# A change to a kernel

A Trainium2 kernel in Tile. Each change is traced through the code before it is run; then its result is given, and at the end why.

## The inputs

From the reference program:

~~~python
D_MODEL = 2048
BATCH = 1
SEQ = 256
DEPTH = 1
HEAD_DIM = 64
BLOCK_Q = 128
SWA_HEADS = 16
SWA_KV_HEADS = 2
SWA_WINDOW = 128
NSA_HEADS = 16
NSA_KV_HEADS = 2
CMP_BLOCK = 32
CMP_STRIDE = 16
CMP_HIDDEN = 256
SEL_BLOCK = 64
SEL_TOPK = 16
SEL_LOCAL = 2
NSA_WINDOW = 512
REL_BUCKETS = 32
REL_MAX_DIST = 4096
REL_HEADS = SWA_HEADS + NSA_HEADS
MEM_LEN = 256
XA_HEADS = 4
XA_HEAD_DIM = 128
D_FF = 4 * D_MODEL
DN_ALPHA = (2.0 * DEPTH) ** 0.25
DN_BETA = (8.0 * DEPTH) ** -0.25
LN_EPS = 1e-5
NEG_INF = -1e30
FORCE_SCORE = 1e4
SPLIT_SIZES = (SWA_HEADS * HEAD_DIM, SWA_KV_HEADS * HEAD_DIM, SWA_KV_HEADS * HEAD_DIM, NSA_HEADS * HEAD_DIM,
               NSA_KV_HEADS * HEAD_DIM, NSA_KV_HEADS * HEAD_DIM, NSA_KV_HEADS * HEAD_DIM,
               NSA_KV_HEADS * HEAD_DIM, NSA_KV_HEADS * HEAD_DIM, NSA_KV_HEADS * HEAD_DIM,
               3 * NSA_HEADS, 2 * D_MODEL)
kernel_name = "hybrid_swa_sink_nsa_gated_deepnorm"
~~~

The reference program's inputs, by name, type and shape:

~~~text
x: float32 [1, 256, 2048]
mem: float32 [1, 256, 2048]
w_in: float32 [1, 2048, 7216]
attn_sinks: float32 [1, 16]
rel_bias_table: float32 [32, 32]
cmp_pos_k: float32 [1, 32, 64]
cmp_w1_k: float32 [1, 2048, 256]
cmp_w2_k: float32 [1, 256, 64]
cmp_pos_v: float32 [1, 32, 64]
cmp_w1_v: float32 [1, 2048, 256]
cmp_w2_v: float32 [1, 256, 64]
w_branch_swa: float32 [1, 1024, 2048]
w_branch_nsa: float32 [1, 1024, 2048]
w_mix_out: float32 [1, 2048, 2048]
ln1_g: float32 [1, 2048]
ln1_b: float32 [1, 2048]
xa_w_q: float32 [1, 2048, 512]
xa_w_kv: float32 [1, 2048, 1024]
xa_w_o: float32 [1, 512, 2048]
ln2_g: float32 [1, 2048]
ln2_b: float32 [1, 2048]
mlp_w1: float32 [1, 2048, 8192]
mlp_w2: float32 [1, 8192, 2048]
ln3_g: float32 [1, 2048]
ln3_b: float32 [1, 2048]
~~~

## The kernel

This version passes the check below. Parts that the changes do not touch are left out, as marked.

~~~python
import math
from contextlib import ExitStack
import numpy as np
import concourse.bass as bass
import concourse.tile as tile
from concourse import mybir
from concourse._compat import with_exitstack
from concourse.masks import make_identity
F32 = mybir.dt.float32
F32R = mybir.dt.float32r
AF = mybir.ActivationFunctionType
OP = mybir.AluOpType
AX = mybir.AxisListType.X
PSUM = bass.MemoryType.PSUM
P = 128
S = 256
D = 2048
KD = D // P
NEG = -1e30
EPS = 1e-5
ALPHA = 2.0 ** 0.25
GELU_C = math.sqrt(2.0 / math.pi)
COL_QA, COL_KA, COL_VA, COL_QB = 0, 1024, 1152, 1280
COL_KC, COL_KS = 2304, 2560
COL_GA, COL_GB = 3120, 5168
RAW_BUFS = 5
AHEAD = 3
CMP_AT = 7
CHUNK = 1072
SPLIT = 1152
def fp(ap):
    return ap.bitcast(F32)
class Chunk:
    def __init__(self, loads, n, mm, pre=None, with_split=None, post=None, cap=AHEAD, extra=None, parts=None, shift=(0, 0)):
        self.loads, self.n, self.mm = loads, n, mm
        self.pre, self.with_split, self.post, self.cap = pre, with_split, post, cap
        self.extra, self.shift = extra, shift
        self.boost = 0
        self.parts = parts or [((lambda r: r[:, :n]),) * 2]
class Parts:
    def __init__(self, *tiles):
        self.tiles = list(tiles)
    def part(self, i, k0, k1):
        return self.tiles[k0 // 8][:, k0 % 8:(k1 - 1) % 8 + 1, i, :]
    def __call__(self, k):
        t = self.tiles[k // 8][:, k % 8]
        return t[:, 0, :], t[:, 1, :]
class Side:
    def __init__(self):
        self.jobs, self.active, self.locks, self.slots = [], [], set(), 0
    def add(self, gen, label):
        self.active.append([gen, label, next(gen)])
    def job(self, gen, label):
        self.jobs.append((gen, label))
    def phase(self, which):
        if which == "pe":
            self.slots += 1
        if which == "pe" and self.jobs and (self.slots % 2 or self.jobs[0][1] not in ("swa", "nsa")):
            gen, label = self.jobs.pop(0)
            self.add(gen, label)
# ... lines 61 to 67 left out
    def require(self, *labels):
        while any(i[1] in labels for i in self.active) or any(j[1] in labels for j in self.jobs):
            self.phase("ev")
            self.phase("pe")
    def take(self, name):
        while name in self.locks:
            yield "pe"
        self.locks.add(name)
    def give(self, name):
        self.locks.remove(name)
@with_exitstack
def layer(ctx: ExitStack, tc: tile.TileContext, x, mem, w_in, attn_sinks, rel_bias_table,
# ... lines 80 to 87 left out
    const = ctx.enter_context(tc.tile_pool(name="const", bufs=1))
    stream = ctx.enter_context(tc.tile_pool(name="stream", bufs=1))
    big = ctx.enter_context(tc.tile_pool(name="big", bufs=1))
    psum = ctx.enter_context(tc.tile_pool(name="psum", bufs=1, space=PSUM))
    def slot(i, shape, dt, name):
        return big.tile(shape, dt, tag=f"T{i}", name=name)
    def bank(tag, name, shape=(P, 512), bufs=None):
        return psum.tile(list(shape), F32, tag=tag, name=name, bufs=bufs or (4 if tag == "acc" else 1))
    idle = const.tile([P, 2], F32R, name="idle")
    nc.vector.memset(fp(idle), 0.0)
    def keep_warm(n, tag):
        if n:
            ps = bank(tag, "warm")
            for _ in range(n):
                nc.tensor.matmul(ps.rearrange("p (a n) -> p a n", n=2), lhsT=idle[:, 0:1].to_broadcast([P, P]),
                                 rhs=idle.unsqueeze(1).to_broadcast([P, 256, 2]), start=True, stop=True)
    ident = const.tile([P, P], F32, name="ident")
    make_identity(nc, ident)
    ones = const.tile([P, 2], F32, name="ones")
    rowmask, mhalf = ones[:, 0:1], ones[:, 1:2]
    nc.vector.memset(rowmask, 1.0)
    nc.vector.memset(rowmask[0:31], 0.0)
    sinks = const.tile([P, 16], F32, name="sinks")
    nc.vector.memset(mhalf, -0.5)
    stats = const.tile([P, 9, 6], F32, name="stats")
    mv = const.tile([P, 2, 2], F32, name="mv")
    rstd = const.tile([P, 2, 2], F32, name="rstd")
    chunks = []
    evac_first = set()
    def two(ap):
        return ap.rearrange("p (a b) -> p a b", a=2)
    state = {"load": 0, "split": 0}
    raws, hs, ls, consumed = {}, {}, {}, set()
    def emit_load():
        c = state["load"]
        raw = stream.tile([P, CHUNK], F32, tag="raw", name="raw", bufs=RAW_BUFS)
        for j, (dst, src) in enumerate(chunks[c].loads):
            (nc.scalar if c == 0 and 0 < j < 3 else nc.sync).dma_start(out=dst(raw), in_=src)
        raws[c] = raw
        state["load"] += 1
    def emit_loads():
        while state["load"] < len(chunks) and (state["load"] < RAW_BUFS or state["load"] - RAW_BUFS in consumed):
            emit_load()
    def split_tile(t):
        first = state["split"] == 0
        if first and t == "h":
            stream.tile([P, 120], F32, tag="pad0", name="pad0")
        new = stream.tile([P, SPLIT], F32R, tag=t, name=t, bufs=AHEAD + 1)
        if first:
            stream.tile([P, 64 if t == "h" else 320], F32, tag="pad" + t, name="pad" + t)
        return new
# ... lines 139 to 155 left out
    def run_chunks():
        for i, ch in enumerate(chunks):
            if ch.pre:
                ch.pre()
# ... lines 160 to 165 left out
            if ch.post:
                ch.post()
                emit_splits(ahead)
                emit_loads()
            side.phase("pe")
    def row_src(w, k, n0, n):
        return w[k * P:(k + 1) * P, n0:n0 + n]
    def mm_x(acc, xh, xl, h, l, cols, first, last, ends=None):
# ... lines 174 to 180 left out
        for s in range(2):
            for lhs, rhs in ((xh, h), (xh, l), (xl, h)):
                for b, (c0, c1) in enumerate(cols):
                    nc.tensor.matmul(acc[s, b], lhsT=lhs(s), rhs=rhs[:, c0:c1], start=False,
                                     stop=lhs is xl and (s, b) == ends)
    def mm_w(acc, xh, xl, h, l, first, last, opens=None, closes=None, cols=None):
        for t, a in enumerate(acc):
            c0 = cols[t] if cols else t * P
            c = slice(c0, c0 + P)
            nc.tensor.matmul(a, lhsT=h[:, c], rhs=xh, start=first and (t % 2 == 0 if opens is None else t in opens),
                             stop=False)
            nc.tensor.matmul(a, lhsT=h[:, c], rhs=xl, start=False, stop=False)
            nc.tensor.matmul(a, lhsT=l[:, c], rhs=xh, start=False,
                             stop=last and (t % 2 == 1 if closes is None else t in closes))
    def block_x(w, kt, n0, n, lhs, evac, tags=("acc",) * 4, pre=None, pres=None, with_split=None, rows_last=0, extra=(),
# ... lines 196 to 201 left out
        for k0 in range(0, kt, a_k):
            def mm(h, l, k0=k0):
                if k0 == 0:
                    tiles = [bank(tags[j], "acc") for j in range(2 * nb)]
                    box["acc"] = {(s, b): tiles[s * nb + b][:, :bw] for s in range(2) for b in range(nb)}
                if rows_last and k0 >= kt - rows_last:
# ... lines 208 to 212 left out
                    if k0 == kt - 1:
                        if halves and rows_last < kt:
                            evac.add(1, nb - 1, box["acc"][1, nb - 1])
                        for s in range(2):
                            for b in range(nb):
                                if halves and (s, b) == (1, nb - 1):
                                    for i, tag in enumerate(halves):
                                        a = bank(tag, "acc")[:, :bw // 2]
                                        mm_rows(held, s, b, a, i * bw // 2)
                                        evac.half(s, b, a, i, rows_last == kt)
# ... lines 223 to 232 left out
            def mm_rows(held, s, b, a=None, c0=0):
                first = 0 if a is None else held[0][0]
                a = box["acc"][s, b] if a is None else a
                c0 += b * bw
                for k, h, l in held:
                    xh, xl = (t[:, s * P:(s + 1) * P] for t in lhs(k))
                    h, l = (t[:, c0:c0 + a.shape[1]] for t in (h, l))
                    nc.tensor.matmul(a, lhsT=xh, rhs=h, start=k == first, stop=False)
                    nc.tensor.matmul(a, lhsT=xh, rhs=l, start=False, stop=False)
                    nc.tensor.matmul(a, lhsT=xl, rhs=h, start=False, stop=k == kt - 1)
            def post():
                evac({(s, b): box["acc"][s, b] for s in range(2) for b in range(nb)})
# ... lines 245 to 254 left out
    def block_w(w, n0, n, rhs, evac, tags=("acc",) * 4, pre=None, kt=KD):
# ... lines 256 to 258 left out
        for k0 in range(0, kt, a_k):
            def mm(h, l, k0=k0):
                if k0 == 0:
                    tiles = [bank(tags[j], "acc") for j in range((nt + 1) // 2)]
                    box["t"] = tiles
                    box["acc"] = [tiles[t // 2][:, (t % 2) * S:(t % 2 + 1) * S] for t in range(nt)]
                for a in range(a_k):
                    k = k0 + a
                    xh, xl = rhs(k)
                    mm_w(box["acc"], xh, xl, h[:, a * n:(a + 1) * n], l[:, a * n:(a + 1) * n], k == 0, k == kt - 1)
            def post():
                evac(box["t"])
            if a_k == 1:
                loads = [(lambda r: r[:, :n], row_src(w, k0, n0, n))]
            else:
                loads = [(lambda r: r[:, :1024].rearrange("p (a n) -> p a n", a=a_k),
                          w[k0 * P:(k0 + a_k) * P, n0:n0 + n].rearrange("(a p) n -> p a n", p=P))]
            chunks.append(Chunk(loads, 1024, mm, pre=pre if k0 == 0 else None, shift=(16, 112),
                                post=post if k0 + a_k == kt else None))
    flip = {"n": 0}
    def copy_any(out_, in_, scale=None):
        flip["n"] ^= 1
        if flip["n"]:
            if scale is None:
                nc.scalar.copy(out_, in_)
            else:
                nc.scalar.mul(out_, in_, scale)
        else:
            if scale is None:
                nc.vector.tensor_copy(out_, in_)
            else:
                nc.vector.tensor_scalar(out_, in_, scale, None, op0=OP.mult)
    def hilo(h_ap, l_ap, src, scale=None):
        if scale is None:
            nc.scalar.copy(h_ap, src)
            nc.vector.tensor_sub(l_ap, src, fp(h_ap))
        else:
            nc.scalar.mul(h_ap, src, scale)
            nc.vector.scalar_tensor_tensor(l_ap, src, scale, fp(h_ap), op0=OP.mult, op1=OP.subtract)
    def transpose_pairs(src, parts, pairs, tag):
        for m in pairs:
            if tag == "mi":
                yield from side.take(tag)
            ps = bank(tag, "tr")
            for k in range(2):
                for s in range(2):
                    c = (2 * m + k) * P
                    nc.tensor.transpose(ps[:, (2 * k + s) * P:(2 * k + s + 1) * P], src[:, s, c:c + P], ident)
            yield "ev"
            hilo(parts.part(0, 2 * m, 2 * m + 2), parts.part(1, 2 * m, 2 * m + 2), ps.rearrange("p (k s) -> p k s", k=2))
            if tag == "mi":
                side.give(tag)
            yield "pe"
    pa_cm = tc.tile_pool(name="pa", bufs=1, reuse_waits="tile")
    pa = pa_cm.__enter__()
    xraw = slot(5, [P, 2, D], F32, "xraw")
    def parts_tile(i, name):
        return slot(i, [P, KD // 2, 2, S], F32R, name)
    xk = Parts(parts_tile(0, "xt0"), parts_tile(1, "xt1"))
    def x_cols(c0, c1):
        return xraw[:, :, c0:c1], x[:, c0:c1].rearrange("(s p) n -> p s n", p=P)
    nc.sync.dma_start(out=x_cols(0, P)[0], in_=x_cols(0, P)[1])
    early = slot(3, [P, 4096], F32, "early")
    kraw = early[:, :768].rearrange("p (i s) -> p i s", i=3)
    oneh, umsk, usb = (early[:32, 768 + 384 * i:1152 + 384 * i] for i in range(3))
    posd = [early[:32, 1920 + P * i:2048 + P * i] for i in range(2)]
    w2k = early[:, 2944:3200].rearrange("p (k n) -> p k n", k=2)
    hr = early[:, 3200:3712].rearrange("p (k g h c) -> p k g h c", k=2, g=2, h=4)
    w2v = early[:, 3712:3840].rearrange("p (k n) -> p k n", k=2)
    ht = early[:, 3840:3904].rearrange("p (t c) -> p t c", t=2)
    post = early[:, 3904:3968].rearrange("p (i c) -> p i c", i=2)
    tab = early[:32, 3968:4000]
    sel = early[:, 4000:4032]
    nc.gpsimd.memset(hr, 0.0)
    udram = tc.dram_tile([32, 384], F32, name="udram")
    memd = tc.dram_tile([P, KD, 8, 32], F32, name="memd")
    tbias = {}
    def load_bias(u):
        t = pa.tile([P, 4, S], F32, tag="tbias", name="tbias", bufs=2)
        ud = udram
        nc.gpsimd.dma_start(out=t, in_=bass.AP(tensor=ud.tensor, offset=ud.offset + 4 * u * 384,
                                               ap=[[1, P], [384, 4], [1, S]]))
        tbias[u] = t
    def small_start():
        for _ in range(8):
            yield "pe"
        yield from side.take("mi")
        ps = bank("mi", "ups")
        nc.tensor.matmul(ps[:32, :384], lhsT=tab, rhs=oneh, start=True, stop=True)
        for i in range(2):
            nc.tensor.transpose(ps[:, 384 + 32 * i:416 + 32 * i], posd[i], ident[:32, :32])
        yield "ev"
        nc.vector.tensor_add(usb, ps[:32, :384], umsk)
        nc.vector.tensor_copy(post, ps[:, 384:448].rearrange("p (i j) -> p i j", i=2))
        side.give("mi")
        nc.gpsimd.dma_start(out=udram, in_=usb)
        yield "pe"
        yield "ev"
        load_bias(0)
        load_bias(1)
    vs = pa.tile([P, 2, 3, 2, P], F32R, name="vs")
    kah = pa.tile([P, 2, S], F32R, name="kah")
    kal = pa.tile([P, 2, S], F32R, name="kal")
    ksh = pa.tile([P, 2, 512], F32R, name="ksh")
    ksl = pa.tile([P, 2, 512], F32R, name="ksl")
    blk = slot(2, [P, 2, KD, 32], F32, "blk")
    bst = slot(4, [P, KD, P], F32R, "bst")
    for i in range(4):
        nc.gpsimd.tensor_copy(sel[32 * i:32 * i + 32], ident[32 * i:32 * i + 32, 32 * i:32 * i + 32])
    nc.gpsimd.memset(blk, 0.0)
    hid = {}
    vcs = pa.tile([P, 2, P], F32R, name="vcs")
    bdh = pa.tile([P, 4, P], F32R, name="bdh")
    bdl = pa.tile([P, 4, P], F32R, name="bdl")
    gt = pa.tile([P, 2, 48], F32, name="gt")
    kc = pa.tile([P, 2, 2, 16], F32R, name="kc")
    nc.gpsimd.memset(fp(bdh), 0.0)
    nc.gpsimd.memset(fp(bdl), 0.0)
    small = {5: [(tab, rel_bias_table), (oneh, onehot), (umsk, umask)],
             6: [(t, pos[0].unsqueeze(1).to_broadcast([32, 2, 64])) for t, pos in zip(posd, (cmp_pos_k, cmp_pos_v))]
             + [(sinks, attn_sinks[0:1, :].to_broadcast([P, 16]))],
             7: [(w2k[:, :, j * 64:(j + 1) * 64], cmp_w2_k[0].rearrange("(k p) d -> p k d", p=P)) for j in range(2)]
             + [(w2v, cmp_w2_v[0].rearrange("(k p) d -> p k d", p=P))]}
    def kv_loads(k):
        rows = w_in[k * P:(k + 1) * P]
        own = [(lambda r: r[:, 128:944], rows[:, COL_KC:COL_KC + 816]),
               (lambda r: r[:, 0:128], rows[:, COL_KA:COL_KA + 128]),
               (lambda r: r[:, 944:1072], rows[:, COL_VA:COL_VA + 128])]
        pieces = {1: (1,), 2: (2,), 3: (3,), 4: (4,), 6: (5,), 8: (6,), 10: (7,)}.get(k, ())
        more = [x_cols(S * m, S * m + S) for m in pieces] + small.get(k, []) if k else [x_cols(P, S)]
        more = [(lambda r, t=t: t, src) for t, src in more]
        return own + more
    KEYS = (464, 496)
    def kv_parts(k):
        def raw(r, b0, n, v):
            return r[:, 128:896].rearrange("p (b v n) -> p b v n", v=2, n=P)[:, b0:b0 + n, v]
        def at(c0, n, b=None):
            def ap(t):
                return t[:, c0:c0 + n * P].rearrange("p (b n) -> p b n", n=P) if b else t[:, c0:c0 + n]
            return ap
        def keys(c0, n, b=None):
            return tuple(at(k0 + c0, n, b) for k0 in KEYS)
        vals = [(lambda r: raw(r, 1, 2, 1), at(0, 2, True)), (lambda r: r[:, 896:1072], at(256, 176))]
        ks = [(lambda r: r[:, 0:128], *keys(0, 128)), (lambda r: raw(r, 0, 3, 0), *keys(128, 3, True)),
              (lambda r: raw(r, 0, 1, 1), *keys(512, 1, True))]
        return vals + ks
    cbox = {}
    def stacks():
        for i, (kh, kl, c0) in enumerate(((kah, kal, 0), (ksh, ksl, 0), (ksh, ksl, S))):
            for g in range(2):
                src = kraw[64 * g:64 * g + 64, i, :]
# ... lines 410 to 419 left out
    def compress_blocks():
        cps = cbox["c"]
        for i in range(2):
            v = cps[:, i * S:(i + 1) * S].rearrange("p (c j t) -> p t j c", j=8, t=2)
            pv = post[:, i, :].rearrange("p (j t) -> p t j", t=2)
            for g in range(2):
# ... lines 426 to 432 left out
                yield "ev"
            hilo(bst[:, :, 64 * i:64 * i + 32], bst[:, :, 64 * i + 32:64 * i + 64], blk[:, i])
            yield "ev"
    def evac_c(acc):
        for t in range(2):
            for b, c0, n in ((0, 0, 2), (2, 304, 1)):
                v = acc[f"x{t}"][:, c0:c0 + n * P].rearrange("p (b g d) -> p b g d", b=n, g=2)
                hilo(vs[:, t, b:b + n, :, 0:64], vs[:, t, b:b + n, :, 64:128], v)
            nc.scalar.activation(gt[:, t], acc[f"x{t}"][:, 256:304], AF.Tanh, scale=0.5)
        nc.scalar.copy(kraw[:, 2, :], acc["w1"][:, :S])
        nc.vector.tensor_copy(kraw[:, 0:2, :], two(acc["w0"]))
        def first():
            yield "ev"
            yield from compress_blocks()
        def second():
            yield "ev"
            yield from stacks()
        side.add(first(), "cblk")
        side.add(second(), "stacks")
    def x_tile(k):
        ps = bank("pt", "xtr")
        for s in range(2):
            nc.tensor.transpose(ps[:, s * P:(s + 1) * P], xraw[:, s, k * P:(k + 1) * P], ident)
        hilo(xk.part(0, k, k + 1), xk.part(1, k, k + 1), ps[:, :S].unsqueeze(1))
    def make_c():
        for k in range(KD):
            def mm(h, l, k=k):
                if k == 0:
                    cbox["acc"] = [bank("acc", "acc") for _ in range(4)]
                    cbox["c"] = bank("o", "acc")
                a = cbox["acc"]
                xh, xl = xk(k)
# ... lines 465 to 478 left out
            def post():
                a = cbox["acc"]
                evac_c({"x0": a[0][:, :432], "x1": a[1][:, :432], "w0": a[2], "w1": a[3]})
            chunks.append(Chunk(kv_loads(k), 1072, mm, post=post if k == KD - 1 else None, parts=kv_parts(k)))
    def make_cmp():
        def chunk(i, k0):
            def mm(h, l):
                if i == 0 and k0 == 0:
                    hid["ps"] = bank("lg", "hid")
                o = hid["ps"][:, i * S:(i + 1) * S]
                for a in range(4):
                    k = k0 + a
                    for part in (h, l):
                        nc.tensor.matmul(o, lhsT=bst[:, k, :], rhs=part[:, a * S:(a + 1) * S],
                                         start=k == 0 and part is h, stop=k == KD - 1 and part is l)
# ... lines 494 to 499 left out
    def compress():
# ... lines 501 to 503 left out
        nc.vector.tensor_copy(hs_[:, S:], hid["ps"][:, S:])
        yield "pe"
        yield from side.take("mi")
        ps = [bank("mi", "hidt"), bank("pt", "hidt")]
        for i in range(2):
            r = slice(64 * i, 64 * i + 64)
# ... lines 510 to 519 left out
        nc.vector.tensor_mul(hq, hq, hx)
        yield "pe"
        yield "ev0"
        nc.scalar.activation(hq, hq, AF.Tanh, scale=GELU_C)
        nc.vector.scalar_tensor_tensor(ht.rearrange("p t c -> p (t c)"), hq[:, :64], 1.0, hx[:, :64], op0=OP.add,
                                       op1=OP.mult)
        nc.vector.scalar_tensor_tensor(hx[:, 64:], hq[:, 64:], 1.0, hx[:, 64:], op0=OP.add, op1=OP.mult)
        nc.vector.tensor_copy(hr.rearrange("p k g h c -> p (k g) h c")[:, :, :, 0:16],
                              hx[:, 64:].rearrange("p (a c) -> p a c", c=16).unsqueeze(2).to_broadcast([P, 4, 4, 16]))
        for _ in range(3):
            yield "pe"
        yield from side.take("mi")
        ps = bank("mi", "kvc")
        for t in range(2):
            nc.tensor.matmul(ps[:, :32], lhsT=w2k[:, t, :], rhs=ht[:, t, :], start=t == 0, stop=t == 1)
        for g in range(2):
            for t in range(2):
                nc.tensor.matmul(ps[:, 64 + 64 * g:128 + 64 * g],
                                 lhsT=hr[:, t, g].rearrange("p h c -> p (h c)"), rhs=w2v[:, t, :],
                                 start=t == 0, stop=t == 1)
        yield "ev"
        side.give("mi")
        hilo(kc[:, :, 0, :], kc[:, :, 1, :], two(ps[:, :32]), 0.0625)
        hilo(vcs[:, :, 0:64], vcs[:, :, 64:128], two(ps[:, 64:192]), 0.5)
    qraw = {}
    def evac_q(i, j, tiles):
        if j == 0:
            qraw[i] = slot(5 - i, [P, 8, S], F32, f"qraw{i}")
        for b, t in enumerate(tiles):
            copy_any(qraw[i][:, 4 * j + 2 * b:4 * j + 2 * b + 2, :], two(t))
        return qraw[i]
    def stack_q(qs, raw):
        for b in range(4):
            for e in range(2):
                if qs is qs_b:
                    yield "ev1"
                elif e == 0:
                    yield "ev"
                src = raw[64 * e:64 * e + 64, 2 * b:2 * b + 2, :]
                h_ap = qs[64 * e:64 * e + 64, 4 * b + e:4 * b + e + 3:2, :]
                l_ap = qs[64 * (1 - e):64 * (1 - e) + 64, 4 * b + e:4 * b + e + 3:2, :]
                nc.scalar.copy(h_ap, src)
                nc.vector.tensor_sub(l_ap, src, fp(h_ap))
    qs_a = qs_b = None
    yt = {}
    class Unit:
        pass
    def unit(u):
        n = Unit()
        n.u, n.nsa, n.g, n.h0 = u, u >= 4, (u % 4) // 2, 4 * (u % 4)
        n.qs = qs_b if n.nsa else qs_a
        n.o = {}
        return n
    def o_bank(n, s):
        n.o[s] = bank(("mi", "o")[s], "o")
        return n.o[s]
    def softmax_job(n, s, qk, regions, order, pv, gate=None, sink=None, first=False, stop=False, done=False, last=False):
        yield "pe"
        lg = bank("lg", "lg")
        for c, w, h, rh, rl in qk:
            o = lg[:, c:c + w]
            if len(rh.shape) == 3:
                o = two(o)
            q = n.qs[:, n.h0 + h, s * P:(s + 1) * P]
            nc.tensor.matmul(o, lhsT=q, rhs=rh, start=True, stop=False)
            nc.tensor.matmul(o, lhsT=q, rhs=rl, start=False, stop=True)
        yield "ev"
        nr = len(regions)
        st = pa.tile([P, 4, 4], F32, tag="st", name="st", bufs=5)
        mx, nm, sm, es = (st[:, i, :nr] for i in range(4))
        p = pa.tile([P, 512], F32, tag="p", name="p", bufs=4)
        for i, (c, w, h) in enumerate(regions):
            nc.vector.tensor_tensor_reduce(p[:, c:c + w], lg[:, c:c + w], tbias[n.u][:, h, :w][:, ::-1], 1.0, -3e38,
                                           OP.add, OP.max, mx[:, i:i + 1])
        if last and n.u + 2 < 8:
            load_bias(n.u + 2)
        if sink:
            sk = sinks[:, n.h0 + sink[0]:n.h0 + sink[1]]
            nc.vector.tensor_max(mx, mx, sk)
        nc.vector.tensor_scalar(nm, mx, -1.0, None, op0=OP.mult)
        if sink:
            nc.vector.tensor_add(es, sk, nm)
        yield "ev0"
        for i, (c, w, h) in enumerate(regions):
            nc.scalar.activation(p[:, c:c + w], p[:, c:c + w], AF.Exp, bias=nm[:, i:i + 1], accum_out=sm[:, i:i + 1])
        if sink:
            nc.scalar.activation(es, es, AF.Exp)
        yield "ev0"
        if sink:
            nc.vector.tensor_add(sm, sm, es)
        nc.vector.reciprocal(sm, sm)
        if gate is not None:
            smv = two(sm) if len(gate.shape) == 3 else sm
            nc.vector.tensor_mul(smv, smv, gate)
        pr = p.rearrange("p (r w) -> p r w", r=nr)
        nc.gpsimd.tensor_mul(pr, pr, sm.unsqueeze(2).to_broadcast([P, nr, 512 // nr]))
        yield "pe"
        pt = bank("pt", "pt")
        for i, b in enumerate(order):
            nc.tensor.transpose(pt[:, i * P:(i + 1) * P], p[:, b * P:(b + 1) * P], ident)
        yield "ev"
        pth = pa.tile([P, 512], F32R, tag="pth", name="pth", bufs=2)
        ptl = pa.tile([P, 512], F32R, tag="ptl", name="ptl", bufs=2)
        hilo(pth, ptl, pt)
        yield "pe"
        o = o_bank(n, s) if first else n.o[s]
        for i, (c, w, v, oc) in enumerate(pv):
            nc.tensor.matmul(o[:, oc:oc + w], lhsT=v, rhs=pth[:, c:c + w], start=first and i == 0, stop=False)
            nc.tensor.matmul(o[:, oc:oc + w], lhsT=v, rhs=ptl[:, c:c + w], start=False, stop=stop and i == len(pv) - 1)
        if done:
            yield "ev"
            name = "b" if n.nsa else "a"
            if name not in yt:
                t = slot(2 if n.nsa else 5, [P, 2, 8, S], F32R, "yt")
                yt[name] = (t[:, 0], t[:, 1])
            yl = pa.tile([64, 512], F32, tag="yl", name="yl", bufs=1)
            y = pa.tile([P, 2, P], F32, tag="y", name="y", bufs=1)
            nc.scalar.copy(yl, o[64:128, :])
            yield "ev1"
            for e in range(2):
                a, b = (t.rearrange("p (k e q) -> p e k q", k=2, e=2)[:, e] for t in (o[0:64, :], yl))
                nc.vector.tensor_add(y[64 * e:64 * e + 64], a, b)
            yield "ev1"
            k0 = 2 * (n.u % 4)
            th, tl = yt[name]
            hilo(th[:, k0:k0 + 2, s * P:(s + 1) * P], tl[:, k0:k0 + 2, s * P:(s + 1) * P], y)
    def swa_unit(u):
        n = unit(u)
        g = n.g
        for hp in range(2):
            hh = (2 * hp, 2 * hp + 1)
            side.job(softmax_job(
                n, 1, [(i * S, S, h, kah[:, g, :], kal[:, g, :]) for i, h in enumerate(hh)],
                [(i * S, S, h) for i, h in enumerate(hh)], (0, 2, 1, 3),
                [(t * S, S, vs[:, t, 2, g, :], hp * S) for t in range(2)],
                sink=(2 * hp, 2 * hp + 2), first=hp == 0, stop=hp == 1, done=hp == 1), "swa")
        side.job(softmax_job(
            n, 0, [(h * P, P, h, kah[:, g, :P], kal[:, g, :P]) for h in range(4)],
            [(h * P, P, h) for h in range(4)], range(4), [(0, 512, vs[:, 0, 2, g, :], 0)],
            sink=(0, 4), first=True, stop=True, done=True, last=True), "swa")
    def cmp_job(n):
        yield "pe"
        g = n.g
        lg = bank("lg", "lgc")
        for s in range(2):
            for h in range(4):
                nc.tensor.matmul(lg[:, (4 * s + h) * 32:(4 * s + h + 1) * 32], lhsT=n.qs[:, n.h0 + h, s * P:(s + 1) * P],
                                 rhs=kc[:, g].rearrange("p a c -> p (a c)"), start=True, stop=True)
        yield "ev"
        p = pa.tile([P, 2, 4, 32], F32, tag="pc", name="pc", bufs=1)
        nc.gpsimd.memset(p, NEG)
        lv = lg[:, :S].rearrange("p (s h a c) -> p a s h c", s=2, h=4, a=2)
        t = tbias[n.u]
        for s, w in ((0, 7), (1, 15)):
            d = p[:, s, :, 0:w]
            nc.vector.tensor_add(d, lv[:, 1, s, :, 0:w], t[:, :, 0:16 * w:16][:, :, ::-1])
            nc.vector.tensor_add(d, lv[:, 0, s, :, 0:w], d)
        pv = p.rearrange("p s h c -> p (s h) c")
        cm = pa.tile([P, 3, 8], F32, tag="cm", name="cm", bufs=1)
        nc.vector.reduce_max(cm[:, 0], pv, axis=AX)
        nc.vector.tensor_sub(pv, pv, cm[:, 0].unsqueeze(2).to_broadcast([P, 8, 32]))
        yield "ev0"
        pf = p.rearrange("p s h c -> p (s h c)")
        nc.scalar.activation(pf, pf, AF.Exp)
        yield "ev0"
        nc.vector.reduce_sum(cm[:, 1], pv, axis=AX)
        nc.vector.reciprocal(cm[:, 1], cm[:, 1])
        nc.vector.tensor_mul(cm[:, 1].rearrange("p (s h) -> p s h", s=2), cm[:, 1].rearrange("p (s h) -> p s h", s=2),
                             gt.rearrange("p s (h j) -> p j s h", j=3)[:, 0, :, n.h0:n.h0 + 4])
        nc.vector.tensor_mul(cm[:, 1, 0:4], cm[:, 1, 0:4], rowmask.to_broadcast([P, 4]))
        nc.gpsimd.tensor_mul(pv, pv, cm[:, 1].unsqueeze(2).to_broadcast([P, 8, 32]))
        yield "pe"
        pt = bank("pt", "ptc")
        for s in range(2):
            nc.tensor.transpose(pt[:, s * P:(s + 1) * P], pf[:, P * s:P * s + P], ident)
        yield "ev"
        ptt = pa.tile([P, 512], F32, tag="p", name="ptt", bufs=4)
        nc.scalar.copy(ptt[:, :S], pt[:, :S])
        for s in (1, 0):
            yield "evb"
            for h in range(4):
                r = slice(32 * h, 32 * h + 32)
                hilo(bdh[r, h, :], bdl[r, h, :], ptt[r, s * P:(s + 1) * P])
            yield "pe"
            o = o_bank(n, s)
            for part in (bdh, bdl):
                nc.tensor.matmul(o, lhsT=vcs[:, g, :], rhs=part.rearrange("p h q -> p (h q)"), start=part is bdh,
                                 stop=False)
    def nsa_unit(u):
        n = unit(u)
        g = n.g
        side.job(cmp_job(n), "nsa")
        for b in range(2):
            for hp in range(2):
                hh = (2 * hp, 2 * hp + 1)
                cols = slice(b * S, b * S + S)
                side.job(softmax_job(
                    n, 1, [(i * S, S, h, ksh[:, g, cols], ksl[:, g, cols]) for i, h in enumerate(hh)],
                    [(i * S, S, h) for i, h in enumerate(hh)], (0, 2, 1, 3),
                    [(t * S, S, vs[:, t, b, g, :], hp * S) for t in range(2)],
                    gate=gt[:, 1].rearrange("p (h j) -> p j h", j=3)[:, 1 + b, n.h0 + 2 * hp:n.h0 + 2 * hp + 2],
                    stop=b == 1 and hp == 1, done=b == 1 and hp == 1), "nsa")
        def rk(t):
            return two(t[:, g, :])[:, :, :P]
        for hp in range(2):
            hh = (2 * hp, 2 * hp + 1)
            side.job(softmax_job(
                n, 0, [(i * S, S, h, rk(ksh), rk(ksl)) for i, h in enumerate(hh)],
                [((2 * i + b) * P, P, h) for i, h in enumerate(hh) for b in range(2)], (0, 2, 1, 3),
                [(b * S, S, vs[:, 0, b, g, :], hp * S) for b in range(2)],
                gate=gt[:, 0].rearrange("p (h j) -> p h j", j=3)[:, n.h0 + 2 * hp:n.h0 + 2 * hp + 2, 1:3],
                stop=hp == 1, done=hp == 1, last=hp == 1), "nsa")
    def evac_qa(tiles):
        raw = evac_q(0, 1, tiles)
        def begin():
            nonlocal qs_a
            qs_a = slot(2, [P, 16, S], F32R, "qs_a")
            yield from stack_q(qs_a, raw)
            yield "pe"
            yield "pe"
            for u in range(4):
                swa_unit(u)
        side.add(begin(), "swa")
    def evac_qb(tiles):
        raw = evac_q(1, 1, tiles)
        def begin():
            nonlocal qs_b
            qs_b = slot(3, [P, 16, S], F32R, "qs_b")
            yield from stack_q(qs_b, raw)
            yield "ev"
            for u in range(4, 8):
                nsa_unit(u)
        side.add(begin(), "nsa")
        side.add(place_blocks(), "blocks")
    make_c()
    evac_first.add(len(chunks) - 1)
    block_w(w_in, COL_QA, 512, xk, lambda tiles: evac_q(0, 0, tiles), tags=("lg", "pt"))
    block_w(w_in, COL_QA + 512, 512, xk, evac_qa)
    for i, ch in enumerate(make_cmp()):
        chunks.insert(KD + CMP_AT + 1 + 2 * i, ch)
    block_w(w_in, COL_QB, 512, xk, lambda tiles: evac_q(1, 0, tiles), pre=lambda: side.require("stacks"))
    block_w(w_in, COL_QB + 512, 512, xk, evac_qb)
    evac_first.add(len(chunks) - 1)
    def merged():
        if "m" not in box:
            box["m"] = slot(4, [P, KD, S], F32, "merged")
        return box["m"]
    def pairs_of(n0, tiles):
        return [(slice(n0 // P + 2 * b, n0 // P + 2 * b + 2), two(t)) for b, t in enumerate(tiles)]
    def evac_ga(n0):
        def evac(tiles):
            m = merged()
            for j, t in pairs_of(n0, tiles):
                nc.scalar.activation(m[:, j], t, AF.Tanh, scale=0.5)
        return evac
    def evac_ba(n0):
        def evac(tiles):
            m = merged()
            for j, t in pairs_of(n0, tiles):
                nc.vector.scalar_tensor_tensor(m[:, j], m[:, j], 1.0, t, op0=OP.add, op1=OP.mult)
        return evac
    def load_rows(dst, src):
        for c in range(0, D, 512):
            yield "ev"
            nc.sync.dma_start(out=dst[:, :, c:c + 512], in_=src[:, c:c + 512].rearrange("(s p) n -> p s n", p=P))
    def place_blocks():
        for k in range(KD):
            for a in range(4):
                yield "ev"
                c = k * P + 32 * a
                nc.sync.dma_start(out=memd[32 * a:32 * a + 32, k], in_=mem[:, c:c + 32].rearrange("(b j) i -> j b i", j=32))
    def load_blocks():
        for k in range(0, KD, 4):
            yield "ev"
            nc.sync.dma_start(out=box["memraw"][:, k:k + 4].rearrange("p k (b i) -> p k b i", i=32), in_=memd[:, k:k + 4])
    def swap_pools():
        side.require("swa", "nsa", "stacks")
        pa_cm.__exit__(None, None, None)
        box["pbcm"] = tc.tile_pool(name="pb", bufs=1, reuse_waits="tile")
        pb = box["pb"] = box["pbcm"].__enter__()
        side.require("blocks")
        box["memraw"] = pb.tile([P, KD, S], F32, tag="memraw", name="memraw")
        side.add(load_blocks(), "memload")
    def evac_gb(n0):
        def evac(tiles):
            if not n0:
                box["tb"] = slot(5, [P, KD, S], F32, "tb")
            for j, t in pairs_of(n0, tiles):
                nc.scalar.activation(box["tb"][:, j], t, AF.Tanh, scale=0.5)
        return evac
    def evac_bb(n0):
        def evac(tiles):
# ... lines 812 to 818 left out
            def g():
                yield "ev"
                box["mt"].tiles.append(parts_tile(5 if n0 else 3, f"mt{n0}"))
                for j in range(n0 // P, n0 // P + 8, 2):
                    hilo(box["mt"].part(0, j, j + 2), box["mt"].part(1, j, j + 2), m[:, j:j + 2])
                    yield "ev"
            side.add(g(), f"mt{n0}")
        return evac
    def yk(name):
        return lambda k: (yt[name][0][:, k, :], yt[name][1][:, k, :])
# ... lines 829 to 839 left out
    def bload(dst, src):
        nc.gpsimd.dma_start(out=dst, in_=src[0:1, :].to_broadcast([P, D]))
    def begin_mix():
# ... lines 843 to 846 left out
        box["kt"] = pb.tile([P, 4, S], F32, name="kt")
        box["v"] = pb.tile([P, 2, 512], F32, name="v")
        box["qt"] = pb.tile([P, 4, S], F32, name="qt")
        box["oth"] = pb.tile([P, 4, S], F32R, name="oth")
        box["otl"] = pb.tile([P, 4, S], F32R, name="otl")
        def memt():
            for _ in range(6):
                yield "pe"
            me.tiles.append(parts_tile(4, "met0"))
            side.require("mt1024")
# ... lines 857 to 859 left out
            for k in range(0, KD + 2, 2):
                if k:
                    hilo(me.part(0, k - 2, k), me.part(1, k - 2, k), two(t[k - 2]))
                if k < KD:
                    t[k] = box["pb"].tile([P, 512], F32, tag="xp", name="memt", bufs=3)
# ... lines 865 to 867 left out
    def evac_res(n0, scale, after=None, between=None, eps=EPS):
# ... lines 869 to 884 left out
        def add(s, b, a):
            v = box["res"][:, s, n0 + 512 * b:n0 + 512 * (b + 1)]
            nc.vector.scalar_tensor_tensor(v, v, scale, a, op0=OP.mult, op1=OP.add)
        def half(s, b, a, i, whole):
            c = n0 + 512 * b + 256 * i
            v = box["res"][:, s, c:c + 256]
            nc.vector.scalar_tensor_tensor(v, v, scale if whole else 1.0, a, op0=OP.mult, op1=OP.add)
            nc.vector.bn_stats(stats[:, 4 * s + c // 512 + i, :], v)
            if i:
                after(s, c // 512, 5)
        evac.add, evac.half = add, half
        return evac
    def norm_stats(s, n=4):
        nc.vector.bn_aggr(mv[:, s, :], stats[:, 4 * s:4 * s + n])
        nc.gpsimd.tensor_tensor(rstd[:, s, 0:1], mv[:, s, 1:2], mhalf, OP.pow)
    def norm_shift(s):
        nc.vector.scalar_tensor_tensor(rstd[:, s, 1:2], mv[:, s, 0:1], -1.0, rstd[:, s, 0:1], op0=OP.mult, op1=OP.mult)
    def norm_a(s, c0, w, add=None, mul=None):
        v = box["res"][:, s, c0:c0 + w]
        gb = box["gb"]
        nc.scalar.activation(v, v, AF.Identity, scale=rstd[:, s, 0:1], bias=rstd[:, s, 1:2])
        (mul or nc.vector).tensor_mul(v, v, gb[:, 0, c0:c0 + w])
        (add or nc.vector).tensor_add(v, v, gb[:, 1, c0:c0 + w])
    def norm_early(s, c0, w):
        v = box["res"][:, s, c0:c0 + w]
        nc.vector.scalar_tensor_tensor(v, v, mv[:, s, 0:1], box["gb"][:, 0, c0:c0 + w], op0=OP.subtract, op1=OP.mult)
    def norm_late(s, c0, w):
        v = box["res"][:, s, c0:c0 + w]
        nc.vector.scalar_tensor_tensor(v, v, rstd[:, s, 0:1], box["gb"][:, 1, c0:c0 + w], op0=OP.mult, op1=OP.add)
    def norm_t(ss, c0, w, tag):
        ps = bank(tag, "ntr")
        for i, s in enumerate(ss):
            for k in range(w // P):
                nc.tensor.transpose(ps[:, i * w + k * P:i * w + (k + 1) * P], box["res"][:, s, c0 + k * P:c0 + (k + 1) * P],
                                    ident)
        return ps
    def norm_c(ss, c0, w, ps):
        k0, k1 = c0 // P, (c0 + w) // P
        for i, s in enumerate(ss):
            rows = slice(s * P, (s + 1) * P)
            hilo(hk.part(0, k0, k1)[:, :, rows], hk.part(1, k0, k1)[:, :, rows],
                 ps[:, i * w:(i + 1) * w].rearrange("p (k s) -> p k s", s=P))
    def norm_rest(items, tags):
        yield "pe"
        for j, (ss, c, w) in enumerate(items):
            ps = norm_t(ss, c, w, tags[j % len(tags)])
            yield "ev"
            norm_c(ss, c, w, ps)
            if j + 2 < len(items):
                for s in items[j + 2][0]:
                    norm_a(s, *items[j + 2][1:])
            yield "pe"
    def mk(k):
        return box["mt"](k)
    def after_mix(s, b):
# ... lines 940 to 945 left out
        def g():
            yield "ev"
            items = [((s,), 512 * c, 512) for c in range(4) for s in range(2)]
            norm_a(0, 0, 512)
            yield "ev"
            norm_a(1, 0, 512)
            yield "ev"
            yield "ev"
            yield from norm_rest(items, ("lg", "pt"))
        side.add(g(), "ln1")
    def mix_pre():
        side.require("mt1024")
    def mix_half():
        side.require("memt")
        box["gb"] = slot(1, [P, 2, D], F32, "gb1")
        bload(box["gb"][:, 0], ln1_g)
        bload(box["gb"][:, 1], ln1_b)
    block_x(w_mix_out[0], KD, 0, 1024, mk, evac_res(0, 2 * ALPHA, eps=4 * EPS), pre=begin_mix)
    evac_first.add(len(chunks) - 1)
    chunks[-8].pre = mix_pre
    block_x(w_mix_out[0], KD, 1024, 1024, mk, evac_res(1024, 2 * ALPHA, after_mix), tags=("lg", "pt", "o", "mi"),
            pre=mix_half)
    def evac_t(name, scale):
        def evac(tiles):
            for b, t in enumerate(tiles):
                copy_any(box[name][:, 2 * b:2 * b + 2, :], two(t), scale)
            if name == "qt":
                for h in range(4):
                    side.job(xa_job(h), f"xa{h}")
        return evac
    def evac_v(n0):
        def evac(acc):
            for (s, b), a in acc.items():
                nc.scalar.copy(box["v"][:, s, n0:n0 + a.shape[1]], a)
        return evac
    def xa_job(h):
        pb = box["pb"]
        yield "pe"
        lg = bank("lg", "xlg")
        for s in range(2):
            nc.tensor.matmul(lg[:, s * S:(s + 1) * S], lhsT=box["qt"][:, h, s * P:(s + 1) * P], rhs=box["kt"][:, h, :],
                             start=True, stop=True)
        yield "ev"
        st = pb.tile([P, 3, 2], F32, tag="xst", name="xst", bufs=4)
        p = pb.tile([P, 2, S], F32, tag="xp", name="xp", bufs=3)
        nc.vector.reduce_max(st[:, 0], two(lg), axis=AX)
        nc.vector.tensor_scalar(st[:, 1], st[:, 0], -1.0, None, op0=OP.mult)
        for s in range(2):
            nc.scalar.activation(p[:, s], lg[:, s * S:(s + 1) * S], AF.Exp, bias=st[:, 1, s:s + 1],
                                 accum_out=st[:, 2, s:s + 1])
        nc.vector.reciprocal(st[:, 2], st[:, 2])
        for s in range(2):
            nc.vector.tensor_scalar(p[:, s], p[:, s], st[:, 2, s:s + 1], None, op0=OP.mult)
        yield "pe"
        pt = bank("pt", "xpt")
        for s in range(2):
            for m in range(2):
                nc.tensor.transpose(pt[:, (2 * m + s) * P:(2 * m + s + 1) * P], p[:, s, m * P:(m + 1) * P], ident)
        yield "ev"
        ptt = pb.tile([P, 2, S], F32, tag="xptt", name="xptt", bufs=4)
        copy_any(ptt, two(pt))
        if h == 2:
            yield "pe"
            yield "ev"
        yield "pe"
        o = bank("mi" if h == 3 else "o", "xo")
        for m in range(2):
            nc.tensor.matmul(o[:, :S], lhsT=box["v"][:, m, h * P:(h + 1) * P], rhs=ptt[:, m, :], start=m == 0, stop=m == 1)
        yield "ev"
        hilo(box["oth"][:, h, :], box["otl"][:, h, :], o[:, :S])
    def kspare(j):
        if j == 0:
            box["kspare"] = box["pb"].tile([P, 4, 1024], F32R, tag="memraw", name="kspare")
        return box["kspare"][:, 2 * j], box["kspare"][:, 2 * j + 1]
    c0 = len(chunks)
    block_w(xa_w_kv[0], 0, 512, me, evac_t("kt", None))
    for j in range(2):
        chunks[c0 + j].extra = lambda j=j: kspare(j)
    for i, b in enumerate((1, 2, 2, 1)):
        chunks[c0 - 2 + i].boost = b
    block_x(xa_w_kv[0], KD, 512, 256, me, evac_v(0))
    block_w(xa_w_q[0], 0, 512, hk, evac_t("qt", 128 ** -0.5), pre=lambda: side.require("ln1"))
    block_x(xa_w_kv[0], KD, 768, 256, me, evac_v(256))
    def pre_wo():
        side.require("xa0")
        box["gb"] = slot(1, [P, 2, D], F32, "gb2")
        bload(box["gb"][:, 0], ln2_g)
        bload(box["gb"][:, 1], ln2_b)
    def after_wo(s, b, n=4):
# ... lines 1035 to 1040 left out
        keep_warm(8, "mi")
        norm_c((0,), 0, 256, norm_t((0,), 0, 256, "lg"))
        norm_late(1, 0, 256)
        keep_warm(3, "mi")
        ps = norm_t((1,), 0, 256, "pt")
        keep_warm(2, "mi")
        norm_early(1, 256, 256)
# ... lines 1048 to 1051 left out
        def g():
            yield "ev"
            norm_a(0, 512, 512)
            items = [((0, 1), 256, 256)]
            for c in range(512, D, 512):
                items += [((0,), c, 512), ((1,), c, 512)]
            yield from norm_rest(items, ("lg", "pt"))
        side.add(g(), "ln2")
        box["pbcm"].__exit__(None, None, None)
        box["pccm"] = tc.tile_pool(name="pc", bufs=1, reuse_waits="tile")
        box["pc"] = box["pccm"].__enter__()
    def between_wo(s, b):
        if (s, b) == (1, 2):
            norm_shift(0)
            norm_a(0, 0, 256, add=nc.gpsimd, mul=nc.gpsimd)
    def mlp_tiles(f):
        if f == 0:
            side.require("ln2")
            box["a"] = [slot(1, [P, KD, S], F32, "a0"), slot(3, [P, KD, S], F32, "a1"),
                        slot(5, [P, KD, S], F32, "a2"), box["pc"].tile([P, KD, S], F32, name="a3")]
    def ok(k):
        return box["oth"][:, k, :], box["otl"][:, k, :]
    block_x(xa_w_o[0], 4, 0, 1024, ok, evac_res(0, ALPHA),
            pres=[pre_wo] + [lambda h=h: side.require(f"xa{h}") for h in range(1, 4)])
    def spare(j):
        if j == 0:
            box["spare"] = box["pb"].tile([P, 4, 1024], F32R, tag="memraw", name="spare")
        return box["spare"][:, 2 * j], box["spare"][:, 2 * j + 1]
    block_x(xa_w_o[0], 4, 1024, 1024, ok, evac_res(1024, ALPHA, after_wo, between_wo), rows_last=4,
            extra=[lambda j=j: spare(j) for j in range(2)], halves=("acc", "o"))
    def evac_a(f):
        def evac(tiles):
            mlp_tiles(f)
            for b, t in enumerate(tiles):
                r = box["pc"].tile([P, 512], F32, tag="relu", name="relu", bufs=2)
                nc.scalar.activation(r, t, AF.Relu)
                k = 8 * f + 2 * b
                nc.vector.tensor_mul(box["a"][k // KD][:, k % KD:k % KD + 2, :], two(t), two(r))
        return evac
    alt = ("lg", "pt", "o", "mi")
    for f in range(8):
        block_w(mlp_w1[0], 1024 * f, 1024, hk, evac_a(f), tags=alt if f % 2 else ("acc",) * 4)
    ahl = {}
    def split_a(k0, n):
        for k in range(k0, k0 + n):
            h = box["pc"].tile([P, S], F32R, tag="ah", name="ah", bufs=7)
            l = box["pc"].tile([P, S], F32R, tag="al", name="al", bufs=7)
            src = box["a"][k // KD][:, k % KD, :]
            nc.scalar.copy(h, src)
            nc.vector.tensor_sub(l, src, fp(h))
            ahl[k] = (h, l)
    def load_gb3():
        box["gb"] = slot(2, [P, 2, D], F32, "gb3")
        bload(box["gb"][:, 0], ln3_g)
        bload(box["gb"][:, 1], ln3_b)
    def store(s, c0, w):
        nc.sync.dma_start(out=out[s * P:(s + 1) * P, c0:c0 + w], in_=box["res"][:, s, c0:c0 + w])
    def finish(s, b, n=4):
        if b == 3:
# ... lines 1111 to 1125 left out
    block_x(mlp_w2[0], 64, 1024, 1024, lambda k: ahl[k], evac_res(1024, ALPHA, finish), tags=alt, with_split=split_a, halves=("acc", "acc"),
            rows_last=6, extra=[lambda: [box["pc"].tile([P, 1024], F32R, tag=f"{t}x", name=f"{t}x", bufs=2)
                                         for t in "hl"]] * 2)
    emit_loads()
    def x_side():
        yield "pe"
        for m in range(1, 8):
            if m > 2:
                yield "pe"
            ps = bank("lg" if m % 2 else "pt", "xtr")
            for k in range(2):
                for s in range(2):
                    c = (2 * m + k) * P
                    nc.tensor.transpose(ps[:, (2 * k + s) * P:(2 * k + s + 1) * P], xraw[:, s, c:c + P], ident)
            yield "ev"
            hilo(xk.part(0, 2 * m, 2 * m + 2), xk.part(1, 2 * m, 2 * m + 2), ps.rearrange("p (k s) -> p k s", k=2))
            yield "pe"
    keep_warm(7, "mi")
    x_tile(0)
# ... lines 1145 to 1149 left out
_INS = ["x", "mem", "w_in", "attn_sinks", "rel_bias_table", "cmp_pos_k", "cmp_w1_k", "cmp_w2_k", "cmp_pos_v",
        "cmp_w1_v", "cmp_w2_v", "w_branch_swa", "w_branch_nsa", "w_mix_out", "ln1_g", "ln1_b", "xa_w_q", "xa_w_kv",
        "xa_w_o", "ln2_g", "ln2_b", "mlp_w1", "mlp_w2", "ln3_g", "ln3_b"]
_BUCKET_STARTS = (16, 23, 32, 46, 64, 91, 128, 182)
def _shape_constants():
    dist = np.arange(384) - 127
    onehot = np.zeros((32, 384), np.float32)
    for i, d in enumerate(dist):
        if 0 <= d < S:
            onehot[d if d < 16 else 15 + sum(d >= s for s in _BUCKET_STARTS), i] = 1.0
    umask = np.zeros((32, 384), np.float32)
    umask[:, dist < 0] = NEG
    umask[:16, dist >= 128] = NEG
    return {"onehot": onehot, "umask": umask}
def kernel(**inputs):
# ... lines 1165 to 1169 left out
    for name, a in inputs.items():
        a = np.ascontiguousarray(a)
        arrays[f"in_{name}_dram"] = a
        args.append(nc.dram_tensor(f"in_{name}_dram", a.shape, mybir.dt.from_np(a.dtype), kind="ExternalInput").ap())
    args.append(nc.dram_tensor("out_0_dram", (1, S, D), F32, kind="ExternalOutput").ap())
# ... lines 1175 to 1179 left out
~~~

## The check

Each version is built for the chip and then run in the instruction-level simulator with its race detector on. The run must end, and the outputs must be finite and agree with the reference within bounds. A version can fail by a data race, a semaphore race, a deadlock, NaN or inf, wrong values, a read of memory that it has not written, or a refusal by the build. The simulator fills memory that was never written with NaN and refuses most reads of bytes that still belong to an earlier tile. Tile gives a tile its slot at its first write; tiles of one tag take their slots in the order in which the code first writes them, while other ready work may be reordered; a deadlock over slots is found when the kernel is built.

## Change 1, to the kernel above

~~~diff
--- before.py
+++ after.py
@@ -332,6 +332,8 @@
     nc.gpsimd.memset(hr, 0.0)
     udram = tc.dram_tile([32, 384], F32, name="udram")
     memd = tc.dram_tile([P, KD, 8, 32], F32, name="memd")
+    pdram = [tc.dram_tile([16, 32, 4, 32], F32, name=f"pdram{i}") for i in range(4)]
+    box2 = {"n": 0}
     tbias = {}
     def load_bias(u):
         t = pa.tile([P, 4, S], F32, tag="tbias", name="tbias", bufs=2)
@@ -614,13 +616,24 @@
         pr = p.rearrange("p (r w) -> p r w", r=nr)
         nc.gpsimd.tensor_mul(pr, pr, sm.unsqueeze(2).to_broadcast([P, nr, 512 // nr]))
         yield "pe"
-        pt = bank("pt", "pt")
-        for i, b in enumerate(order):
-            nc.tensor.transpose(pt[:, i * P:(i + 1) * P], p[:, b * P:(b + 1) * P], ident)
+        pd = pdram[box2["n"] % 4]
+        box2["n"] += 1
+        for i in range(4):
+            nc.sync.dma_start(out=pd[:, :, i].rearrange("a r c -> r a c"),
+                              in_=p[32 * i:32 * i + 32, :].rearrange("r (a c) -> r a c", c=32))
+        yield "pe"
+        pm = pa.tile([P, 512], F32, tag="pm", name="pm", bufs=1)
+        nc.sync.dma_start(out=pm.rearrange("p (b n) -> p b n", b=4),
+                          in_=pd.rearrange("(b j) r i c -> (j r) b (i c)", b=4))
+        yield "pe"
         yield "ev"
+        pt = pa.tile([P, 512], F32, tag="p", name="pt", bufs=4)
+        nc.vector.transpose(pt, pm)
+        if order[1] == 2:
+            pt = pt.rearrange("p (a b n) -> p b a n", a=2, b=2)
         pth = pa.tile([P, 512], F32R, tag="pth", name="pth", bufs=2)
         ptl = pa.tile([P, 512], F32R, tag="ptl", name="ptl", bufs=2)
-        hilo(pth, ptl, pt)
+        hilo(*[t.rearrange("p (b a n) -> p b a n", a=2, b=2) if order[1] == 2 else t for t in (pth, ptl)], pt)
         yield "pe"
         o = o_bank(n, s) if first else n.o[s]
         for i, (c, w, v, oc) in enumerate(pv):
~~~

### Trace

1. Hunks, in order.
   - Setup: four DRAM tiles `pdram0..3` of shape [16,32,4,32], 65,536 elements each, and the counter `box2`.
   - `softmax_job`: the PSUM tile `pt` (tag "pt") and its four TensorE transposes go. Four stores p→`pd` on the sync queue come in, then a load into the new SBUF tag "pm" ([P,512], bufs=1), then a VectorE transpose into a second tile of tag "p" (bufs=4). Two more `yield "pe"` appear.
   - `hilo` now takes SBUF input, with permuted 4-D views when `order[1] == 2`.

2. Does the store address the right elements? `pd[:, :, i].rearrange("a r c -> r a c")` is [32,16,32], and so is `p[32*i:32*i+32]` split with c=32. So pd[a,r,i,c] = p[32i+r, 32a+c]. For i=0 partitions 0..31 are written out, for i=2 64..95, for i=3 96..127. All 65,536 elements of `pd` are written before the load, and the partition sits in dim 0 of the SBUF side.

3. Does the load match? In "(b j) r i c -> (j r) b (i c)" with b=4, j has stride 32·4·32 = 4096 and r has stride 128. Since 32·128 = 4096, (j r) merges into 128 rows of stride 128. (i c) merges into 128 contiguous elements, and b has stride 16384. Both sides are [128,4,128], giving pm[32j+r, 128b+32i+c] = p[32i+r, 128b+32j+c].

4. Does the VectorE transpose finish the job? The Trainium skill (VectorE page) says this transpose works on independent 32×32 blocks, SBUF to SBUF. Block (j, b, i) swaps r and c, so pt[32j+c, 128b+32i+r] = p[32i+r, 128b+32j+c]. With k=32j+c and q=32i+r, pt[k,128b+q] = p[q,128b+k], which is the full 128×128 transpose of block b at place b. The 32-block limit is met by the DRAM shuffle.

5. Is the order (0,2,1,3) kept? The source view "p (a b n) -> p b a n" takes block 2a+b, and the target view "p (b a n)" places it at 2b+a. Place 1 (b=0,a=1) gets block 2, place 2 (b=1,a=0) gets block 1, and places 0 and 3 are unchanged. For `range(4)`, `order[1]` is 1 and nothing is permuted. This equals the removed loop.

6. Operands: `nc.scalar.copy(h_ap, src)` and `nc.vector.tensor_sub(l_ap, src, fp(h_ap))` get [128,2,2,128] views, all starting at partition 0, so the two SBUF inputs of the subtraction share a quadrant. GpSimd touches no PSUM here. The TensorE transposes that left carried only their own waits, and the tag "pt" bank keeps its other users.

7. Can DRAM reuse race? Job 0 and job 4 share `pdram0`. These are tiles like `udram` and `memd`, and Tile orders the store of job 4 after the load of job 0 through the tile's access history. The DMA page warns that one queue does not order two DMAs; here a tracked dependence gives the semaphore wait. No unordered pair is found.

8. Can tag "p" deadlock? Each softmax job now first-writes two tiles of it. A job's `p` has the four stores as its last readers, emitted before its `pt`, and those stores need neither "pm" nor another "p" slot. `pt` is written and read within one step. A cycle would need a store waiting on `pd` of a job four back whose load waits on "pm", itself waiting on a "p" slot. With swa and nsa jobs popped only at odd slots, about three jobs lie between a `p` and its `pt`. `phase` is partly left out, so the count is approximate, but no cycle appears.

9. Do the two extra `pe` steps cross `o` banks? `cmp_job` has no extra steps. It first-writes the "o" bank at its third `pe` and the "mi" bank at its fourth. The preceding unit's last softmax job, popped two slots earlier, does its PV at its fifth `pe`, which comes one slot before the new unit's "o" write, and where the old unit is an nsa unit its s=1 work is four slots older. For "mi", each unit holds its own `n.o`, and the old tile's last read, two `ev` phases after its PV, is emitted before the new first write. Order closes it.

10. Does the new 2,048-byte "pm" fit per partition?
   - `big`: six slots of 16,384 = 98,304.
   - `stream`: raw 5·4,288 = 21,440; h and l 4·4,608 each = 36,864; pads 480+256+1,280 = 2,016. Total 60,320.
   - `const`: 8+512+8+64+216+16+16 = 840.
   - `pa` before: tbias 8,192; vs 6,144; kah and kal 4,096; ksh and ksl 8,192; vcs 1,024; bdh and bdl 4,096; gt 384; kc 256; st 320; p 8,192; pth and ptl 8,192; yl 2,048; y 1,024; pc 1,024; cm 96. Total 53,280.
   
   Sum before: 98,304+60,320+840+53,280 = 212,744. The SBUF page gives 224 KiB less 16 KiB of descriptor scratch, about 208 KiB (212,992 bytes). The passing kernel has 248 bytes left.

11. After the change `pa` is 55,328 and the sum 214,792, which is 1,800 bytes over. Does anything give space back? The removed `pt` was in PSUM, and the new `pt` shares tag "p" at the same size. Nothing in SBUF shrinks. `pb` and `pc` open only after `pa` closes, so they neither add nor help. `compress` is partly left out; any further tile there could only raise the sum.

12. Which term is soft? The three pad tiles are never written. Without their 2,016 bytes the sum would be 212,776, about at the limit. Their position in `split_tile`, around the first h and l tiles, only has an effect if they reserve space in the pool. The sum with pads is therefore the likelier one, though not certain.

13. Weighing: the arithmetic of the new transpose, the permutation, the DRAM ordering and the slots all close. The one open fault is space, which is met at the build before any instruction runs. The forecast is that the build refuses the kernel because "pm" does not fit in `pa`; if the pads cost nothing, the version might pass.

Verdict before the run: the build refuses it (chance of passing: 36 in 100).

### Result

The version was refused by the build.

~~~text
ValueError: Not enough space for pool "pa" with 54.03125 kb per partition, max_allocated=0 in MemoryType.SB. There was 52.03125 kb per partition left
  Pool allocated at kernel.py:313
  line 1189, in kernel: layer(tc, *args)
~~~

## Trying a fix

Steps 10 to 12 found this fault. The message's 52.03125 kb left is the old `pa` total of 53,280 bytes, and 54.03125 kb is step 11's 55,328. The gap is exactly `pm`'s 2,048 bytes, a slot that an existing equal-sized one, `yl`'s, can supply.

~~~diff
--- before.py
+++ after.py
@@ -623,5 +623,5 @@
                               in_=p[32 * i:32 * i + 32, :].rearrange("r (a c) -> r a c", c=32))
         yield "pe"
-        pm = pa.tile([P, 512], F32, tag="pm", name="pm", bufs=1)
+        pm = pa.tile([P, 512], F32, tag="yl", name="pm", bufs=1)
         nc.sync.dma_start(out=pm.rearrange("p (b n) -> p b n", b=4),
                           in_=pd.rearrange("(b j) r i c -> (j r) b (i c)", b=4))
~~~

`pm` and `yl` both take 2,048 bytes per partition, so `pa` returns to 53,280, exactly what is left. The new risk is a slot cycle: a `pm` load may wait for the two additions that read an older job's `yl`, and a `yl` may wait for a younger job's VectorE transpose. Neither reader appears to need the waiting tile. The DRAM shuffle and tag "p" have not yet been run, which keeps the forecast moderate. Chance of passing: 62 in 100.

The patched version deadlocked.

~~~text
DeadlockException: Deadlock detected!
Tile acc_2205 (needed by I-2224, InstMatmult from kernel.py::190) is waiting for a slot of tag 'acc' (without tag= or offset=, a tile's tag is its name) of pool 'psum' (bufs=4); all of that tag's slots are held by acc_1817, acc_2202, acc_2203, acc_2204.
Tile yl_2135 (needed by I-2137, InstTensorCopy from kernel.py::650) is waiting for a slot of tag 'yl' (without tag= or offset=, a tile's tag is its name) of pool 'pa' (bufs=1); all of that tag's slots are held by pm_2124.
Tile raw_2176 (needed by I-2177, InstDMACopy from kernel.py::125) is waiting for a slot of tag 'raw' (without tag= or offset=, a tile's tag is its name) of pool 'stream' (bufs=5); all of that tag's slots are held by raw_1899, raw_1954, raw_1999, raw_2051, raw_2094.
If the tiles on a line above must be live at the same time, raise bufs= for their tag or give some of them another tag.
[cut]
~~~

### A second try, on top of the first

The space fault is gone, and the first patch brought this one. Each printed line names one slot wait. `yl_2135` waits at line 650 for `pm_2124`, the load of a younger job. `pm` is loaded at a "pe" step, the older job's `nc.scalar.copy(yl, ...)` comes next, and the younger transpose comes only after a further "pe" and an "ev". ScalarE then waits for VectorE work emitted later, and later ScalarE copies likely wait behind it; `acc_1817` and the raw slots fit this. The message is cut, so that chain is inferred. A repair needs slots whose last readers are emitted first. Tag "p" can hold `p` and `pm`, and "ptl" can lend its slot to `pt`, consumed in one step. The two added "pe" yields also delay the last PV beside `cmp_job`'s "mi" write; dropping them restores the old order.

~~~diff
--- before.py
+++ after.py
@@ -622,11 +622,9 @@
             nc.sync.dma_start(out=pd[:, :, i].rearrange("a r c -> r a c"),
                               in_=p[32 * i:32 * i + 32, :].rearrange("r (a c) -> r a c", c=32))
-        yield "pe"
-        pm = pa.tile([P, 512], F32, tag="yl", name="pm", bufs=1)
+        pm = pa.tile([P, 512], F32, tag="p", name="pm", bufs=4)
         nc.sync.dma_start(out=pm.rearrange("p (b n) -> p b n", b=4),
                           in_=pd.rearrange("(b j) r i c -> (j r) b (i c)", b=4))
-        yield "pe"
         yield "ev"
-        pt = pa.tile([P, 512], F32, tag="p", name="pt", bufs=4)
+        pt = pa.tile([P, 512], F32, tag="ptl", name="pt", bufs=2)
         nc.vector.transpose(pt, pm)
         if order[1] == 2:
~~~

`pa` stays at 53,280 bytes, because "p" and "ptl" slots are 2,048 bytes each. A job's `p` is last read by its stores before its `pm` is written, and `pt` ends in the step that begins it, after the previous job's PV has been emitted. Steps fall as in the passing kernel. The risks are "p" taking two tiles per softmax job, "ptl" having only two slots, and the DRAM shuffle, whose values have not yet been checked. Chance of passing: 66 in 100.

The patched version passed the check.

The run confirms that `pa` fits and that the slot deadlock is gone; the patched version was not run on a chip. For the check it cures the fault and keeps the DRAM shuffle. It gives up the two steps between stores, load and transpose. No run tested the three edits alone. That dropping the yields was needed, and that the previous PV comes before `pt`, are guesses at the partly left-out `phase`; so is the ScalarE chain. The first forecast's "Neither reader appears to need the waiting tile" was likely false. The second try's "beside `cmp_job`'s "mi" write" does not fit step 9's count: there the delayed PV falls one slot before the "o" write, two before the "mi" write.

## Why change 1 failed

The deciding rule comes from the refusal: a pool must fit in the space left per partition when it is opened. Before the change the transposed block lay in PSUM, so the SBUF pool paid nothing for it, and the old `pa` filled the remainder exactly. The first patch showed a second rule: a slot's new tile waits for the last reader of the old one, so sharing a tag with only one slot (`bufs=1`) is safe only where that reader does not in turn wait for the new tile.

On a chip. The build refuses this version, so no program exists and nothing reaches a chip.

The trace in hindsight. The forecast was right. Steps 10 and 11 decided it, and their totals for `pa` match the message to the byte.

Step 10 is false in "has 248 bytes left": nothing was spare; the 248 likely lies in padding and in the page's rounded 208 KiB. Step 11's "1,800 bytes over" should be 2,048.

Step 8's "about three jobs" is too many: three `pe` yields separate `p` from `pt`, and jobs pop on odd slots, giving one or two if each phase advances once; this rests on the partly left-out `phase`. Its "A cycle would need" is too narrow as well: it follows only the waits between tiles, but an instruction can also wait behind an earlier one on its engine's in-order queue, as the first patch's deadlock likely did.

Step 12 guessed about the pads. The result makes it likely that they count: without their 2,016 bytes, step 10's terms would leave 55,544, well above the 53,280 that the message gives. It also shows no further `pa` space hidden in `compress`; a tile there under an existing tag would not show.

The build stopped at the space, so steps 8 and 9 were never tested on the version as traced. The patched version passed, which bears out the arithmetic of steps 2 to 5 in that form.

To carry over. When a change adds an SBUF tile to a pool of a nearly full kernel, sum every pool in bytes, pads included, and treat a few hundred spare bytes as possibly none, since left-out tiles or padding may hold them. Before lending a slot of equal size from another tag, follow the last readers of both tiles through the interleaved jobs.
